# A change to a kernel

A Trainium2 kernel in raw Bass. Each change is traced through the code before it is run; then its result is given, and at the end why.

## The inputs

From the reference program:

~~~python
D_MODEL = 1024
BATCH = 1
SEQ = 2048
DEPTH = 1
GRID_W = 64
CTX_LEN = 256
D_MIX = D_MODEL
D_CONF = D_MIX // 4
D_SC = D_MIX // 4
GLA_HEADS = 4
GLA_DK = D_MIX // 4 // GLA_HEADS
GLA_DV = D_MIX // 2 // GLA_HEADS
GLA_RANK = 16
GLA_TAU = 16.0
GLA_CHUNK = 32
CONF_K = 31
SC_K = 3
N_EXPERTS = 16
EC_FACTOR = 2
D_EXPERT = D_MODEL
EPS = 1e-6
CONF_IN = 2 * D_CONF
GLA_QK = GLA_HEADS * GLA_DK
GLA_V = GLA_HEADS * GLA_DV
SC_IN = 3 * D_SC
OFF_Q = CONF_IN
OFF_K = OFF_Q + GLA_QK
OFF_V = OFF_K + GLA_QK
OFF_AF = OFF_V + GLA_V
OFF_AB = OFF_AF + GLA_RANK
OFF_R = OFF_AB + GLA_RANK
OFF_SC = OFF_R + GLA_V
D_IN = OFF_SC + SC_IN
SPLITS = [OFF_Q, OFF_K, OFF_V, OFF_AF, OFF_AB, OFF_R, OFF_SC]
kernel_name = 'hybrid_conformer_gla_shortconv_ec_moe_dit'
_drawn_inputs = setup_inputs
def setup_inputs(seed: int = 0) -> dict:
    key = jax.random.key(seed)
    ks = jax.random.split(key, 32)
    f32 = jnp.float32
    nrm = lambda k, shape, scale: jax.random.normal(k, shape, f32) * scale
    L = DEPTH
    return {
        'x': nrm(ks[0], (BATCH, SEQ, D_MODEL), 1.0),
        'c': nrm(ks[1], (BATCH, D_MODEL), 1.0),
        'ctx': nrm(ks[2], (BATCH, CTX_LEN, D_MODEL), 1.0),
        'c_ctx': nrm(ks[3], (D_MODEL,), 1.0),
        'ada_w': nrm(ks[4], (L, D_MODEL, 6 * D_MODEL), 0.5 * D_MODEL ** -0.5),
        'ada_b': nrm(ks[5], (L, 6 * D_MODEL), 0.02),
        'norm1_w': 1.0 + nrm(ks[6], (L, D_MODEL), 0.02),
        'norm2_w': 1.0 + nrm(ks[7], (L, D_MODEL), 0.02),
        'w_in': nrm(ks[8], (L, D_MODEL, D_IN), D_MODEL ** -0.5),
        'conf_dw_w': nrm(ks[9], (L, CONF_K, D_CONF), CONF_K ** -0.5),
        'conf_dw_b': nrm(ks[10], (L, D_CONF), 0.02),
        'conf_ln_w': 1.0 + nrm(ks[11], (L, D_CONF), 0.02),
        'conf_ln_b': nrm(ks[12], (L, D_CONF), 0.02),
        'gla_wa_f': nrm(ks[13], (L, GLA_RANK, GLA_QK), GLA_RANK ** -0.5),
        'gla_ba_f': nrm(ks[14], (L, GLA_QK), 0.02),
        'gla_wa_b': nrm(ks[15], (L, GLA_RANK, GLA_QK), GLA_RANK ** -0.5),
        'gla_ba_b': nrm(ks[16], (L, GLA_QK), 0.02),
        'gla_gn_w': 1.0 + nrm(ks[17], (L, GLA_V), 0.02),
        'sc_w': nrm(ks[18], (L, SC_K, D_SC), SC_K ** -0.5),
        'sc_b': nrm(ks[19], (L, D_SC), 0.02),
        'w_out': nrm(ks[20], (L, D_MIX, D_MODEL), D_MIX ** -0.5),
        'router_w': nrm(ks[21], (L, D_MODEL, N_EXPERTS), D_MODEL ** -0.5),
        'exp_w1': nrm(ks[22], (L, N_EXPERTS, D_MODEL, D_EXPERT), D_MODEL ** -0.5),
        'exp_w3': nrm(ks[23], (L, N_EXPERTS, D_MODEL, D_EXPERT), D_MODEL ** -0.5),
        'exp_w2': nrm(ks[24], (L, N_EXPERTS, D_EXPERT, D_MODEL), D_EXPERT ** -0.5),
        'final_norm_w': 1.0 + nrm(ks[25], (D_MODEL,), 0.02),
    }
def setup_inputs(seed=0):
    import zlib
    import numpy as np
    out = dict(_drawn_inputs(seed))
    spreads = {}
    factors = {'ctx': 6.679,
     'c_ctx': 8.0,
     'norm1_w': 6.098,
     'norm2_w': 23.129,
     'conf_dw_b': 64.0,
     'conf_ln_w': 200.0,
     'conf_ln_b': 200.0,
     'gla_wa_f': 3.759,
     'gla_ba_f': 64.0,
     'gla_wa_b': 2.969,
     'gla_ba_b': 64.0,
     'gla_gn_w': 64.0,
     'sc_b': 64.0,
     'final_norm_w': 22.204}
    for name, (base, spread) in spreads.items():
        noise = np.random.default_rng([zlib.crc32(name.encode()), seed]).standard_normal(out[name].shape)
        drawn = base * np.exp(spread * noise) if base else spread * noise
        out[name] = __import__('jax').numpy.asarray(drawn.astype(out[name].dtype))
    for name, factor in factors.items():
        out[name] = (out[name] * factor).astype(out[name].dtype)
    return out
~~~

## The kernel

This version passes the check below. Parts that the changes do not touch are left out, as marked.

~~~python
import math
from contextlib import ExitStack
import concourse.bass as bass
from concourse import mybir
F32 = mybir.dt.float32
F32R = mybir.dt.float32r
BF16 = mybir.dt.bfloat16
F16 = mybir.dt.float16
I32 = mybir.dt.int32
U32 = mybir.dt.uint32
ALU = mybir.AluOpType
ACT = mybir.ActivationFunctionType
AX = mybir.AxisListType
P = 128
D = 1024
KD = D // P
# ... lines 17 to 19 left out
NT = L // P
# ... lines 21 to 34 left out
NE = 16
# ... lines 36 to 59 left out
def rsqrt(nc, link, y, x, t):
    link(nc.vector.tensor_scalar(y.bitcast(I32), x.bitcast(I32), 1, None, ALU.logical_shift_right))
    link(nc.vector.tensor_scalar(y.bitcast(I32), y.bitcast(I32), -1.0, float(0x5F3759DF), ALU.mult, ALU.add))
    for _ in range(3):
        link(nc.vector.tensor_tensor(t, y, y, ALU.mult))
        link(nc.vector.scalar_tensor_tensor(t, t, -0.5, x, ALU.mult, ALU.mult))
        link(nc.vector.scalar_tensor_tensor(y, t, 1.5, y, ALU.add, ALU.mult))
def phase_project(nc, v, sem, block, low, top, tail):
# ... lines 68 to 144 left out
    with ExitStack() as st:
# ... lines 146 to 186 left out
        bank, (zb, bvk, bu, bsf, bsb) = v.bank[0:NBANK], v.bank[NBANK:8]
        tpb = [zb, bvk, bu, bsf]
        S = {n: sem("b_" + n) for n in (
# ... lines 190 to 192 left out
            "logits_ready", "head_exps", "head_products", "v_turned",
# ... lines 194 to 209 left out
      "k_read": (S["k_read"], NJ), "o_read": (S["o_read"], 4 * HEADS),
                  "logits_ready": (S["logits_ready"], NJ)}
# ... lines 212 to 216 left out
        def wait(eng, s, value):
            if value > 0:
                eng.wait_ge(S[s], value)
# ... lines 220 to 261 left out
        def back_step(dve, g, k):
# ... lines 263 to 265 left out
            nc.vector.scalar_tensor_tensor(v.state[g][B, c, :], v.state[g][B, c + 1, :], v.pair_decay[B, g, c:c + 1],
                                           v.state[g][B, c, :], ALU.mult, ALU.add).then_inc(backward[g], 1)
        @block.sync
        def _(sp):
# ... lines 270 to 275 left out
            def gate_weights(h):
                if h >= 2:
                    sp.wait_ge(S["logits_ready"], 5 * (h - 1))
# ... lines 279 to 284 left out
            def part_loads(j):
# ... lines 286 to 296 left out
                wait(sp, "logits_ready", j)
# ... lines 298 to 401 left out
        def _(pool):
# ... lines 403 to 414 left out
            pool.memset(v.ident[:, :], 0.0).then_inc(S["constants_set"], 1)
# ... lines 416 to 419 left out
            pool.affine_select(out=v.ident[:, :], in_=v.ident[:, :], compare_op=ALU.not_equal, fill=1.0,
# ... lines 421 to 443 left out
        def _(act):
            def split(i):
# ... lines 446 to 449 left out
                nc.scalar.activation(weights_of(i)[0][:, :, 0:m], raw_of(i)[:, :, 0:m], ACT.Copy).then_inc(S["w_hi_ready"], 1)
            def evict(u):
# ... lines 452 to 457 left out
                if kind == "g":
                    wait(act, "tap_added", CONF_K * g_tiles.index(i))
                    nc.scalar.activation(zbuf[:, n * NB:(n + 1) * NB], src, ACT.Copy).then_inc(S["act_read"], 1)
# ... lines 461 to 467 left out
                nc.scalar.activation(stage[slot_of[u]][0:m, 0:w], src,
                                     ACT.Silu if kind == "r" else ACT.Copy).then_inc(S["act_read"], 1)
            def logs(j):
                w = span(j)[1]
                act.wait_ge(S["logits_ready"], j + 1)
# ... lines 473 to 479 left out
            def value_rows(j):
# ... lines 481 to 484 left out
                nc.scalar.activation(vtok[:, 0:np_, :], bvk[:, 0:np_ * P], ACT.Copy).then_inc(S["v_read"], 1)
# ... lines 486 to 510 left out
            def key_rows(j):
# ... lines 512 to 514 left out
                nc.scalar.activation(ktok[:, 0:np_, :], bvk[:, 0:np_ * P], ACT.Copy).then_inc(S["k_read"], 1)
            def early_scores(j):
# ... lines 517 to 519 left out
                nc.scalar.activation(pt[:, :, :], bsf[:, :].rearrange("p (j i) -> p j i", i=P), ACT.Copy
                                     ).then_inc(S["early_copied"], 1)
            def update(j):
# ... lines 523 to 525 left out
                nc.scalar.activation(ust[B, 0:np_, :], bu[B, 0:np_ * P], ACT.Copy).then_inc(S["u_read"], 1)
            def outputs(j):
# ... lines 528 to 530 left out
                nc.scalar.activation(ost[:, :], bsf[:, :], ACT.Copy).then_inc(S["o_read"], 1)
# ... lines 532 to 543 left out
            def normal(i):
                act.wait_ge(S["roots_ready"], i // 2 + 1)
                nc.scalar.activation(xb[i % NX][:, :], xb[i % NX][:, :], ACT.Copy, scale=rst[:, i:i + 1]
# ... lines 547 to 607 left out
        def _(dve):
# ... lines 609 to 622 left out
            def deferred(d):
# ... lines 624 to 636 left out
                nc.vector.scalar_tensor_tensor(to, xb[d % 5][:, :], col, to, ALU.mult, ALU.add).then_inc(S["piece_added"], 1)
# ... lines 638 to 640 left out
            def rows():
                dve.wait_ge(S["rows_loaded"], 48)
                dve.wait_ge(S["mods_turned"], 1)
                nc.vector.tensor_tensor(m16[:, :], bsf[0:16, 0:P], a16[:, :], ALU.add).then_inc(S["rows_ready"], 1)
                nc.vector.tensor_tensor(m8, bsf[0:8, P:2 * P], a8, ALU.add).then_inc(S["rows_link"], 1)
                dve.wait_ge(S["rows_link"], 1)
                nc.vector.scalar_tensor_tensor(m8, m8, 1.0, n8, ALU.add, ALU.mult).then_inc(S["rows_ready"], 1)
            def masks(j):
# ... lines 649 to 654 left out
                nc.vector.scalar_tensor_tensor(pt[:, :, :], v.ident[:, :].unsqueeze(1).to_broadcast(wide), 1.0, pt[:, :, :],
                                               ALU.add, ALU.mult).then_inc(S["masked"], 1)
            def decays(j):
# ... lines 658 to 665 left out
                nc.vector.tensor_tensor_scan(bs[F, 0:w], begin[F, 0:w], ke[F, 0:w], 0.0, ALU.mult, ALU.add)
                nc.vector.tensor_tensor_scan(bs[B, 0:w][:, ::-1], begin[B, 0:w], ke[B, 0:w][:, ::-1], 0.0,
                                             ALU.mult, ALU.add).then_inc(S["head_products"], 1)
# ... lines 669 to 679 left out
                nc.vector.tensor_tensor(gsum[:, 0:np_], end2[:, :, 0], end2[:, :, 1], ALU.add).then_inc(S["head_products"], 1)
# ... lines 681 to 711 left out
            def forward(j):
# ... lines 713 to 718 left out
                for t in range(nf):
# ... lines 720 to 722 left out
                    else:
                        of = t - 1 if t else (1 if c0 == 2 else 3)
                        nc.vector.scalar_tensor_tensor(ust[F, t, :], ust[F, of, :], v.pair_decay[F, h, c0 + t:c0 + t + 1],
                                                       bu[F, t * P:(t + 1) * P], ALU.mult, ALU.add
                                                       ).then_inc(S["forward_ready"], 1)
            def tap(ch, k):
# ... lines 729 to 732 left out
                if k == 0:
                    dve.wait_ge(S["z_ready"], 4 * (ch + 1))
                    wait(dve, "conv_stored", 16 * ch)
                    nc.vector.tensor_scalar(acc[:, :], zbuf[:, :], wcol, v.vcol[:, R_DWB + ch:R_DWB + ch + 1],
                                            ALU.mult, ALU.add).then_inc(S["tap_added"], 1)
# ... lines 738 to 740 left out
                nc.vector.scalar_tensor_tensor(a3[:, :, lo:hi], z3[:, :, lo + s:hi + s], wcol,
                                               a3[:, :, lo:hi], ALU.mult, ALU.add).then_inc(S["tap_added"], 1)
# ... lines 743 to 756 left out
            link(nc.vector.tensor_scalar(st2, st1, 1.0, None, ALU.add))
# ... lines 758 to 764 left out
            for g in range(4):
                nc.vector.tensor_copy(pick2[32 * g:32 * g + 32, :], v.ident[32 * g:32 * g + 32, 32 * g:32 * g + 2]
# ... lines 767 to 775 left out
            link(nc.vector.tensor_tensor(modt, bvk[:, 0:32].rearrange("p (j s) -> p s j", s=2),
                                         v.vcol[:, R_AB:R_AB + 16].unsqueeze(1).to_broadcast([P, 2, 16]), ALU.add))
            link(nc.vector.tensor_copy(v.shift1[:, :, :], modt[:, :, 0:8]))
            nc.vector.scalar_tensor_tensor(v.scale1[:, :, :], modt[:, :, 8:16], 1.0,
                                           v.vcol[:, R_N1:R_N1 + 8].unsqueeze(1).to_broadcast([P, 2, 8]),
                                           ALU.add, ALU.mult).then_inc(S["mod_ready"], 1)
# ... lines 782 to 825 left out
        def _(pe):
# ... lines 827 to 842 left out
            def turn_rows(n):
# ... lines 844 to 847 left out
                for t, i in enumerate(groups[g]):
                    last = nc.tensor.transpose(tpb[n % 4][:, t * P:(t + 1) * P], xb[i % NX][:, k * P:(k + 1) * P],
                                               v.ident[:, :])
# ... lines 851 to 879 left out
            def logits(j):
# ... lines 881 to 886 left out
                nc.tensor.matmul(zb[:, 0:w], wab[:, h % 2, :], af[:, 0:w], start=True, stop=True
                                 ).then_inc(S["logits_ready"], 1)
            def turn(src, j, signal):
                for t in range(span(j)[1] // P):
                    last = nc.tensor.transpose(bvk[:, t * P:(t + 1) * P], src[:, t * P:(t + 1) * P], v.ident[:, :])
# ... lines 892 to 927 left out
            nc.tensor.transpose(bu[:, 0:2 * KD], crow, v.ident[0:2 * KD, 0:2 * KD]).then_inc(S["c_turned"], 1)
# ... lines 929 to 935 left out
            nc.tensor.transpose(zb[:, 0:NVR], vrow[0:NVR, :], v.ident[0:NVR, 0:NVR]).then_inc(S["vectors_turned"], 1)
# ... lines 937 to 939 left out
            for u in range(NSLOT):
                if u in (17, 19, 21):
                    sum_pieces((u - 17) // 2)
                if u == 22:
                    pe.wait_ge(S["mods_read"], 1)
                    nc.tensor.transpose(bsf[0:16, 0:P], mcol[:, 0:16], v.ident[:, :])
                    nc.tensor.transpose(bsf[0:8, P:2 * P], mcol[:, 16:24], v.ident[:, :]).then_inc(S["mods_turned"], 1)
# ... lines 947 to 968 left out
def tail_stage(nc, v, sem, low, high):
    NBK, TILES = L // NB, NB // P
    HALF = D // 2
    NQ = 2 * NT
# ... lines 973 to 976 left out
        def take(name, shape, dt=F32):
            tile = nc.alloc_sbuf_tensor_at(name, shape, dt, offset=at[0])
            at[0] += -(-math.prod(shape[1:]) * 4 // 32) * 32
            return tile
        return take, at
    if True:
        AREA = KD * NB * 4
        def area(n, part):
            return place(low + (4 * part + n) * AREA)[0]
        cat = [area(0, i)(f"cat{i}", [P, KD, NB]) for i in range(2)]
        take = area(0, 1)
        sr_first, scu_first = [take(f"srf{i}", [P, NB]) for i in range(2)], take("scuf", [P, 3, NB + 2])
        wo_hi, wo_lo = ([area(1 + i, part)(f"{n}{i}", [P, 4, D], F32R) for i in range(2)]
                        for part, n in enumerate(("wo_hi", "wo_lo")))
        raw = [area(1 + i, 1)(f"wo_raw{i}", [P, 4, D]) for i in range(2)]
        take = area(3, 0)
        ct_hi = [take(f"ct_hi{i}", [P, KD, P], F32R) for i in range(2)]
        ct_lo = [take(f"ct_lo{i}", [P, KD, P], F32R) for i in range(2)]
        take = area(3, 1)
        mb, h2t = take("mb", [P, 3, D]), take("h2t", [P, KD, P])
        take, at = place(high + HEADS * (L // P + 2) * DV * 4)
        qp = [take(f"qp{i}", [P, NB]) for i in range(2)]
        sq, rs = [take(f"sq{i}", [P, NB]) for i in range(2)], [take(f"rs{i}", [P, NB]) for i in range(2)]
        ones = take("ones", [P, P])
        sr = [take(f"sr{i}", [P, NB]) for i in range(2)]
        v.rows_at = at[0]
# ... lines 1003 to 1009 stand in the diff
        def gates_of(i):
            return (sr_first if i < HEADS else sr)[i % 2]
        def short_of(m):
            return scu_first if m < 2 else scu
        by, (bt, bl, bm, bi, bn) = v.bank[0:3], v.bank[3:8]
        S = {n: sem("d_" + n) for n in (
            "ones_set", "conv_loaded", "query_loaded0", "query_loaded1", "query_ahead0", "query_ahead1", "gate_loaded0", "gate_loaded1", "short_loaded",
            "w_loaded0", "w_loaded1", "w_hi_ready", "w_lo_ready",
            "mean_ready", "centred", "squares_ready", "squares_summed", "log_ready", "root_ready", "scaled",
            "inter_ready", "added", "gated", "silu_ready", "short_product", "short_link", "short_ready",
# ... lines 1020 to 1026 stand in the diff
        def norm_bank(i):
            return bl if i < HEADS and i % 2 else bn
        def query_of(i):
            return sr[i % 2] if i in (2, 3) else qp[i % 2]
        def query_sem(i):
            return S[f"query_ahead{i % 2}"] if i in (2, 3) else S[f"query_loaded{i % 2}"]
        def done(eng, *names):
            for n in names:
                eng.wait_ge(*v.done[n])
        def stages_done(eng, r):
            for s, n in v.stage_done[r]:
                eng.wait_ge(s, n)
        def wait(eng, s, value):
            if value > 0:
                eng.wait_ge(S[s], value)
        def mixing(q):
            n, k = q // 8 + 1, q % 8
            return [(n, k)] if n < NBK else []
        def block_in(sp, n):
            if n >= 2:
                sp.wait_ge(S["cat_lo_ready"], TILES * (n - 1))
            if n == 1:
                sp.wait_ge(S["gated"], HEADS)
                sp.wait_ge(S["short_ready"], 2)
            wait(sp, "centred", n)
            for ch in range(2):
# ... lines 1053 to 1075 left out
                r = OFF_SC + j * DCONF + ch * P
                sp.dma_start(short_of(m)[:, j, to:to + hi - lo], v.uT[r:r + P, LC + lo:LC + hi]
                             ).then_inc(S["short_loaded"], 16)
        def sync_ahead(sp, r):
            if r == 2:
                done(sp, "area2")
                block_in(sp, 0)
                for i in range(HEADS):
                    query_in(sp, i)
                stages_done(sp, 2)
                gate_in(sp, 0)
                gate_in(sp, 1)
            if r == 4:
                stages_done(sp, 4)
                short_in(sp, 0)
            if r == 5:
                short_in(sp, 1)
            if r == 7:
                gate_in(sp, 2)
                gate_in(sp, 3)
        def sync_body(sp):
            done(sp, "multiplied", "rows_stored")
            block_in(sp, 1)
            sp.dma_start(mb[:, :, :], v.modrows.rearrange("(j n) -> j n", n=D).partition_broadcast(P)
                         ).then_inc(S["mods_loaded"], 16)
            query_in(sp, HEADS)
# ... lines 1102 to 1108 stand in the diff
                    query_in(sp, HEADS * n + 1)
                short_in(sp, 2 * n)
                gate_in(sp, HEADS * n)
                gate_in(sp, HEADS * n + 1)
                if n > 1:
                    block_in(sp, n)
                query_in(sp, HEADS * n + 2)
                short_in(sp, 2 * n + 1)
                query_in(sp, HEADS * n + 3)
                gate_in(sp, HEADS * n + 2)
                gate_in(sp, HEADS * n + 3)
            sp.wait_ge(S["recycled"], 1)
            sp.wait_ge(S["gated"], HEADS * NBK)
            v.route.gate_loads(sp)
            sp.wait_ge(S["y_ready"], NQ)
            v.route.first_expert(sp)
            sp.wait_ge(S["aff_ready"], NT)
            v.route.weights_out(sp)
        def pool_ahead(pool, r):
            if r == 0:
                done(pool, "logits_ready")
                pool.memset(ones[:, :], 1.0).then_inc(S["ones_set"], 1)
            if r in (4, 6):
                done(pool, f"area{r}")
                i = r // 2 - 2
                pool.dma_start(raw[i][:, :, :], v.w_out[0, 4 * i * P:4 * (i + 1) * P, :].rearrange("(k p) n -> p k n", p=P)
                               ).then_inc(S[f"w_loaded{i}"], 16)
        def pool_body(pool):
            def x_in(t):
                if t >= 2:
                    pool.wait_ge(S[f"x2_stored{t % 2}"], 16 * (t // 2))
                pool.dma_start(xt[t % 2][:, :], v.x[0, t * P:(t + 1) * P, :]).then_inc(S[f"x_loaded{t % 2}"], 16)
            def store(t):
                pool.wait_ge(S["x2_ready"], 2 * t + 2)
                pool.dma_start(v.x2d[t * P:(t + 1) * P, :], xt[t % 2][:, :]).then_inc(S[f"x2_stored{t % 2}"], 16)
                pool.wait_ge(S["h2_ready"], t + 1)
# ... lines 1145 to 1150 stand in the diff
                store(t)
                if t + 2 < NT:
                    x_in(t + 2)
                if t == 2:
                    pool.wait_ge(S["left"], 4)
                    v.recycle()
                    pool.sem_inc(S["recycled"], 1)
                if t == NT - 4:
                    pool.wait_ge(S["gated"], HEADS * NBK)
                    v.route.masks(pool)
                if t == NT - 3:
                    v.route.tables(pool)
            for i in range(2):
                pool.wait_ge(S[f"x2_stored{i}"], 8 * NT)
                pool.wait_ge(S[f"h2_stored{i}"], 8 * NT)
        def pe_mean(pe, n):
            pe.wait_ge(S["conv_loaded"], 32 * (n + 1))
            wait(pe, "log_ready", 5 * (n - 1) + 1)
            for ch in range(2):
                last = nc.tensor.matmul(bm[:, :], ones[:, :], cat[n % 2][:, ch, :], start=(ch == 0), stop=(ch == 1))
            last.then_inc(S["mean_ready"], 1)
        def pe_spread(pe, n):
            pe.wait_ge(S["centred"], n + 1)
            for ch in range(2):
                pe.wait_ge(S["squares_ready"], 6 * n + ch + 1)
# ... lines 1176 to 1212 left out
                pe_inter(pe, 2)
                pe_inter(pe, 3)
            if r in (5, 6):
                pe_norm(pe, 2 * (r - 5))
                pe_norm(pe, 2 * (r - 5) + 1)
        def tensor_body(pe):
            def multiply(q):
                t, half = divmod(q, 2)
                if half == 0:
                    pe.wait_ge(S["cat_lo_ready"], t + 1)
                wait(pe, "y_read", q - 2)
                c = slice(half * HALF, (half + 1) * HALF)
                for k in range(KD):
                    if t == 0:
                        pe.wait_ge(S["w_lo_ready"], k + 1)
                    last = mm3(nc, by[q % 3][:, :], ct_hi[t % 2][:, k, :], ct_lo[t % 2][:, k, :],
                               wo_hi[k // 4][:, k % 4, c], wo_lo[k // 4][:, k % 4, c], start=(k == 0), stop=(k == KD - 1))
                last.then_inc(S["y_ready"], 1)
            def turn(t, b):
                pe.wait_ge(S["h2_ready"], t + 1)
                apart = t == NT - 1 and b == 1
                if not apart:
                    wait(pe, "turn_read", 2 * t + b)
                for j in range(4):
                    k = 4 * b + j
# ... lines 1238 to 1263 stand in the diff
                    pe.wait_ge(S["recycled"], 1)
                    pe.wait_ge(S["gated"], HEADS * NBK)
                for _ in range({NQ - 1: 4, NQ: 1, NQ + 2: 3}.get(q, 0)):
                    v.route.gate(pe, n_gate)
                    n_gate += 1
            pe.wait_ge(S["aff_ready"], NT // 2)
            pe.wait_ge(S["y_read"], NQ - 2)
            v.route.turn_weights(pe, 0)
            for _ in range(4):
                v.route.gate(pe, n_gate)
                n_gate += 1
            pe.wait_ge(S["aff_ready"], NT)
            v.route.turn_weights(pe, 1)
            v.route.n_gate = n_gate
        def w_high(act, k):
            act.wait_ge(S[f"w_loaded{k // 4}"], 16)
            nc.scalar.activation(wo_hi[k // 4][:, k % 4, :], raw[k // 4][:, k % 4, :], ACT.Copy).then_inc(S["w_hi_ready"], 1)
        def act_square(act, n, s):
            wait(act, "squares_summed", 6 * n + s - 1)
            if s < 2:
                act.wait_ge(S["centred"], n + 1)
            else:
                act.wait_ge(S["added"], HEADS * n + s - 1)
            nc.scalar.activation(sq[s % 2][:, :], cat[n % 2][:, s, :], ACT.Square).then_inc(S["squares_ready"], 1)
        def act_root(act, n, r):
# ... lines 1289 to 1329 left out
                act_root(act, 0, 1)
                act_root(act, 0, 2)
                w_high(act, 3)
            if r == 7:
                act_root(act, 0, 3)
                act_root(act, 0, 4)
                w_high(act, 4)
        def scalar_body(act):
            def cat_hi(t):
                wait(act, "y_ready", 2 * (t - 1))
                if t % TILES == 0:
                    n = t // TILES
                    act.wait_ge(S["gated"], HEADS * (n + 1))
                    act.wait_ge(S["silu_ready"], 2 * (n + 1))
                    act.wait_ge(S["short_ready"], 2 * (n + 1))
                nc.scalar.activation(ct_hi[t % 2][:, :, :], cat[t // TILES % 2][:, :, cols(t)], ACT.Copy
                                     ).then_inc(S["cat_hi_ready"], 1)
            def row_root(t):
                c = slice(t, t + 1)
                act.wait_ge(S["x2_ready"], 2 * t + 2)
                nc.scalar.activation(h2[t % 2][:, :], xt[t % 2][:, :], ACT.Square, accum_out=ssq[:, c]
                                     ).then_inc(S["row_squares"], 1)
                act.wait_ge(S["row_squares"], t + 1)
                nc.scalar.activation(lns[:, c], ssq[:, c], ACT.Ln, bias=v.epsc[:, :], scale=1.0 / D
                                     ).then_inc(S["row_log"], 1)
                act.wait_ge(S["row_log"], t + 1)
# ... lines 1356 to 1365 stand in the diff
                                     accum_out=esum[:, t:t + 1]).then_inc(S["exp_ready"], 1)
            done(act, "multiplied")
            act.sem_inc(S["left"], 1)
            cat_hi(0)
# ... lines 1370 to 1383 stand in the diff
                    cat_hi((q + 1) // 2)
                if q == NQ - 6:
                    act.wait_ge(S["recycled"], 1)
                    act.wait_ge(S["gated"], HEADS * NBK)
                    v.route.wide_silu(act)
        def w_low(dve, k):
            dve.wait_ge(S["w_hi_ready"], k + 1)
            nc.vector.tensor_tensor(wo_lo[k // 4][:, k % 4, :], raw[k // 4][:, k % 4, :], wo_hi[k // 4][:, k % 4, :],
                                    ALU.subtract).then_inc(S["w_lo_ready"], 1)
        def dve_centre(dve, n):
            dve.wait_ge(S["mean_ready"], n + 1)
            z = cat[n % 2][:, 0:2, :]
            nc.vector.scalar_tensor_tensor(z, bm[:, :].unsqueeze(1).to_broadcast([P, 2, NB]), -1.0 / DCONF, z,
                                           ALU.mult, ALU.add).then_inc(S["centred"], 1)
        def dve_add(dve, i):
            n, h = divmod(i, HEADS)
            dve.wait_ge(S["inter_ready"], i + 1)
            dve.wait_ge(o_loaded[h], 16 * (n + 1))
            o = cat[n % 2][:, 2 + h, :]
            nc.vector.tensor_tensor(o, o, inter_bank(i)[:, :], ALU.add).then_inc(S["added"], 1)
        def dve_scale_conv(dve, n):
            dve.wait_ge(S["root_ready"], 5 * n + 1)
            z = cat[n % 2][:, 0:2, :]
            nc.vector.tensor_tensor(z, z, rs[5 * n % 2][:, :].unsqueeze(1).to_broadcast([P, 2, NB]), ALU.mult
                                    ).then_inc(S["scaled"], 1)
        def dve_gate(dve, i):
# ... lines 1410 to 1423 left out
        def dve_short(dve, m):
# ... lines 1425 to 1433 left out
            dve_short_link(dve, nc.vector.tensor_scalar(y, z[:, 1:NB + 1], w(1), v.vcol[:, R_SCB + ch:R_SCB + ch + 1],
                                               ALU.mult, ALU.add))
            dve_short_link(dve, nc.vector.scalar_tensor_tensor(y[:, lo:], z[:, lo:NB], w(0), y[:, lo:], ALU.mult, ALU.add))
            dve_short_link(dve, nc.vector.scalar_tensor_tensor(y[:, :hi - 2], z[:, 2:hi], w(2), y[:, :hi - 2],
                                                      ALU.mult, ALU.add))
# ... lines 1439 to 1477 left out
        def vector_body(dve):
# ... lines 1479 to 1482 left out
            def result(q):
# ... lines 1484 to 1487 left out
                    dve.wait_ge(S["mods_loaded"], 16)
                if half == 0 and t >= 2:
                    dve.wait_ge(S[f"h2_stored{t % 2}"], 16 * (t // 2))
                    dve.wait_ge(S["turned"], 2 * (t - 1))
                y = h2[t % 2][:, c]
                nc.vector.tensor_tensor(y, by[q % 3][:, :], mb[:, 0, c], ALU.mult).then_inc(S["y_read"], 1)
                dve.wait_ge(S["y_read"], q + 1)
                if half == 0:
                    dve.wait_ge(S[f"x_loaded{t % 2}"], 16 * (t // 2 + 1))
                nc.vector.tensor_tensor(xt[t % 2][:, c], xt[t % 2][:, c], y, ALU.add).then_inc(S["x2_ready"], 1)
            def normal(t):
                dve.wait_ge(S["row_root"], t + 1)
                nc.vector.scalar_tensor_tensor(h2[t % 2][:, :], xt[t % 2][:, :], rst[:, t:t + 1], mb[:, 2, :],
                                               ALU.mult, ALU.mult).then_inc(S["h2_link"], 1)
                dve.wait_ge(S["h2_link"], t + 1)
                nc.vector.tensor_tensor(h2[t % 2][:, :], h2[t % 2][:, :], mb[:, 1, :], ALU.add).then_inc(S["h2_ready"], 1)
            def soft_max(t):
                dve.wait_ge(S["logits_ready"], t + 1)
                nc.vector.tensor_reduce(nmax[:, t:t + 1], bl[:, 0:NE], AX.X, ALU.max, negate=True
                                        ).then_inc(S["max_ready"], 1)
            def normalise(t):
                dve.wait_ge(S["exp_ready"], t + 1)
                nc.vector.reciprocal(erec[:, t:t + 1], esum[:, t:t + 1]).then_inc(S["soft_link"], 1)
                dve.wait_ge(S["soft_link"], t + 1)
                nc.vector.tensor_scalar(v.aff[:, t, :], v.aff[:, t, :], erec[:, t:t + 1], None, ALU.mult
# ... lines 1513 to 1527 stand in the diff
                    normal((q - 2) // 2)
                if q % 2 and (q + 1) // 2 < NT:
                    cat_lo((q + 1) // 2)
                if q == NQ - 2:
                    dve.wait_ge(S["recycled"], 1)
                    v.route.same_masks(dve)
            dve.wait_ge(S["aff_ready"], NT)
        def emit(block):
            block.gpsimd(pool_body)
            block.sync(sync_body)
            block.tensor(tensor_body)
            block.scalar(scalar_body)
            block.vector(vector_body)
        t = Env()
        t.sync_ahead, t.pool_ahead, t.tensor_ahead, t.scalar_ahead, t.vector_ahead, t.emit = (
            sync_ahead, pool_ahead, tensor_ahead, scalar_ahead, vector_ahead, emit)
        return t
def route_stage(nc, v, sem, low, high):
    SUB = 16
    GE = 8
    FAR = 4096
    HALF_WAY = 24576.0
    ROUNDS, EXACT = 15, 11
    GATES = 2
    TD = 7
    def place(start):
        at = [start]
        def take(name, shape, dt=F32, size=4):
            tile = nc.alloc_sbuf_tensor_at(name, shape, dt, offset=at[0])
            at[0] += -(-math.prod(shape[1:]) * size // 32) * 32
            return tile
        return take, at
    if True:
        AREA = KD * NB * 4
        take, at = place(high)
# ... lines 1563 to 1567 left out
        onesb, before, far = (take(n, [P, P], BF16, 2) for n in ("onesb", "before", "far"))
        begin = take("r_begin", [P, NE, NT], BF16, 2)
# ... lines 1570 to 1576 left out
        take, at = place(v.short_at)
        afft, over, thr_wide = take("afft", [P, 2 * P]), take("over", [P, 3, 2 * P], BF16, 2), take("thr_wide", [P, P])
        above, eq, cum_above, cum_eq = (take(n, [P, NE, NT], BF16, 2) for n in ("above", "eq", "cum_above", "cum_eq"))
        assert at[0] <= v.short_at + 3 * (NB + 2) * 4
        take, at = place(low + 6 * AREA + 4096 * 1)
        hot_high, hot_low, hot_token = (take(n, [P, 2 * NT, SUB, GE], F16, 2) for n in ("hot_high", "hot_low", "hot_token"))
        slot_above, slot = take("slot_above", [P, NE, NT]), take("slot", [P, NE, NT])
        high16, low16 = take("high16", [P, NT, NE], F16, 2), take("low16", [P, NT, NE], F16, 2)
# ... lines 1585 to 1588 left out
        S = {n: sem("r_" + n) for n in (
            "apart_ready", "row_ready", "quarter_ready", "steps_made", "mask8_ready", "scan_set", "steps_set", "lanes_ready",
            "before_ready", "far_ready", "same_ready",
            "aff_turned", "aff_stored", "silu_ready", "bias_loaded", "parts_counted", "counts_summed", "thr_spread", "thr_turned",
            "masks_ready", "scans_ready", "above_ranked", "ties_ranked", "above_read", "hot_low_ready", "low_weighted",
            "tokens_placed", "hot_high_ready", "blocks_ready", "found_ready", "list_ready", "gate_ready",
# ... lines 1595 to 1600 left out
        def ranked(bank):
            return bank[:, 0:NT * NE].rearrange("p (e t) -> p e t", t=NT)
# ... lines 1603 to 1638 left out
        def wide_silu(act):
            nc.scalar.activation(silu_c[:, :, :], v.scol[:, :, 0:1].to_broadcast([P, KD, P]), ACT.Copy
                                 ).then_inc(S["silu_ready"], 1)
            nc.scalar.activation(far[:, :], v.ident[:, :], ACT.Copy, scale=float(-FAR)).then_inc(S["far_ready"], 1)
        def same_masks(dve):
            dve.wait_ge(S["apart_ready"], 1)
            nc.vector.tensor_scalar(apart8[:, :], apart[:, :], GE - 1, None, ALU.bitwise_and).then_inc(S["mask8_ready"], 1)
            nc.vector.tensor_scalar(apart[:, :], apart[:, :], NE - 1, None, ALU.bitwise_and).then_inc(S["mask8_ready"], 1)
# ... lines 1647 to 1652 left out
        def turn_weights(pe, i):
            nc.tensor.transpose((bthr, beq)[i][:, 0:P],
                                v.aff[:, 8 * i:8 * i + 8, :].rearrange("p t e -> p (t e)"), v.ident[:, :]
# ... lines 1656 to 1666 left out
        def emit(block):
            @block.tensor
            def _(pe):
                pe.wait_ge(S["same_ready"], 1)
                n_gate = route.n_gate
# ... lines 1672 to 1681 left out
                nc.tensor.transpose(bthr[:, 0:P], thr_wide[:, :], v.ident[:, :]).then_inc(S["thr_turned"], 1)
# ... lines 1683 to 1685 left out
                nc.tensor.matmul(babove[:, 0:NT * NE], before[:, :], above[:, :, :], start=True, stop=False)
                nc.tensor.matmul(babove[:, 0:NT * NE], far[:, :], above[:, :, :], start=False, stop=False)
                pe.wait_ge(S["masks_ready"], 2)
                nc.tensor.matmul(beq[:, 0:NT * NE], before[:, :], eq[:, :, :], start=True, stop=False)
                nc.tensor.matmul(beq[:, 0:NT * NE], far[:, :], eq[:, :, :], start=False, stop=False)
# ... lines 1691 to 1693 left out
                nc.tensor.matmul(beq[:, 0:NT * NE], onesb[:, :], cum_above[:, :, NT - 1:NT].to_broadcast([P, NE, NT]),
# ... lines 1695 to 1712 left out
                for s in range(2):
                    r = slice(s * 64, s * 64 + 64)
                    for b in range(SUB):
                        last = nc.tensor.matmul((btok, bcnt)[s][:, 0:NE].rearrange("p (g e) -> p g e", e=GE),
# ... lines 1717 to 1720 left out
            def _(act):
# ... lines 1722 to 1729 left out
                nc.scalar.activation(slot_above[:, :, :], ranked(babove), ACT.Copy).then_inc(S["above_read"], 1)
                act.wait_ge(S["steps_set"], 3)
                for t in range(TD, NT):
                    if t == TD or t % 4 == 0:
                        act.wait_ge(S["hot_low_ready"], t // 4 + 1)
                    nc.scalar.activation(hot_token[:, 2 * t:2 * t + 2, :, :], hot_low[:, 2 * t:2 * t + 2, :, :], ACT.Copy,
                                         scale=token[:, t:t + 1]).then_inc(S["tokens_placed"], 1)
            @block.vector
            def _(dve):
# ... lines 1739 to 1747 left out
                for i in range(ROUNDS):
                    tried = cand[:, :] if i else steps_of[:, 0, :]
                    dve.wait_ge(S["steps_made"], i + 2)
                    for j in range(3):
                        nc.vector.tensor_scalar(over[:, j, :], afft[:, :], tried[:, j + 1:j + 2].bitcast(F32), None,
                                                ALU.is_ge, ALU.add, accum_out=part_count[:, j:j + 1]
# ... lines 1754 to 1760 left out
                    if i < EXACT:
                        link(nc.vector.tensor_scalar(cand[:, :], base[:, :], inc[:, 0:1], None, ALU.add))
                    else:
                        link(nc.vector.tensor_scalar(step[:, :], inc[:, 0:1], 0.0, None, ALU.add))
# ... lines 1765 to 1767 left out
                least = bthr[:, 0:NE].unsqueeze(2).to_broadcast([P, NE, NT])
# ... lines 1769 to 1774 left out
                for i, (src, cum) in enumerate(((above, cum_above), (eq, cum_eq))):
                    dve.wait_ge(S["masks_ready"], i + 1)
                    nc.vector.tensor_tensor_scan(flat(cum[:, :, :]), flat(begin[:, :, :]), flat(src[:, :, :]), 0.0,
                                                 ALU.mult, ALU.add).then_inc(S["scans_ready"], 1)
# ... lines 1779 to 1782 left out
                link(nc.vector.tensor_scalar(high16[:, :, :], token_major, HALF_WAY - (SUB - 1) / 2, None, ALU.add))
                link(nc.vector.scalar_tensor_tensor(low16[:, :, :], token_major, HALF_WAY, high16[:, :, :],
                                                    ALU.add, ALU.subtract))
# ... lines 1786 to 1806 left out
                def gate_rows(i):
                    c = slice(i * 512, (i + 1) * 512)
                    return nc.vector.tensor_tensor(v.gate2[:, c], bgate[i][:, :], bias2[:, c], ALU.add)
                gate_rows(0)
                dve.wait_ge(S["list_ready"], 1)
                for s, bank in enumerate((btok, bcnt)):
                    nc.vector.tensor_scalar(v.gidx[s][:, :], bank[:, 0:1], 0.0, None, ALU.add
                                            ).then_inc(v.s_gather_index, 1)
                for s, bank in enumerate((btok, bcnt)):
                    nc.vector.tensor_copy(v.tok[:, :, s], bank[:, 0:NE])
                link(gate_rows(1))
        route = Env()
        route.gate_loads, route.first_expert, route.weights_out, route.masks, route.tables = (
            gate_loads, first_expert, weights_out, masks, tables)
        route.wide_silu, route.same_masks, route.turn_weights, route.gate, route.emit = (
            wide_silu, same_masks, turn_weights, gate, emit)
        return route
# ... lines 1824 to 1833 left out
def phase_experts(nc, v, sem, block, start):
    NI, NR = 24, 4
    FD = KD
    with ExitStack() as st:
# ... lines 1838 to 1855 left out
        gates = [sb(f"gates{i}", [P, NE]) for i in range(2)]
# ... lines 1857 to 1864 left out
        S = {n: sem("e_" + n) for n in (
            "w_hi_ready", "w_lo_ready", "item_multiplied", "silu_ready", "hidden_ready", "hidden_hi_ready",
            "hidden_lo_ready", "turned", "x_hi_ready", "x_lo_ready", "y_ready", "gathered0", "gathered1",
            "scattered0", "scattered1", "scatter_over", "gates_loaded0", "gates_loaded1", "scatter_index_ready",
            "pause_set", "carried", "weight_loaded", "squares_ready", "row_ready", "rows_stored", "sum_ready",
            "row_log_ready", "row_root_ready", "last_summed", "picked_ready", "picked_stored", "dve_link")}
# ... lines 1871 to 1874 left out
        def wait(eng, s, value):
            if not isinstance(value, int) or value > 0:
                eng.wait_ge(s, value)
# ... lines 1878 to 1893 left out
        def loop(eng, body):
            body(0, True, False)
            with eng.Fori(1, NE - 1) as e:
                body(e, False, False)
            body(NE - 1, False, True)
        if True:
            @block.sync
            def _(sp):
                with sp.Fori(1, NE) as e:
# ... lines 1903 to 1906 left out
                sp.wait_ge(S["scatter_over"], NE - 1)
                for g, (first, end) in enumerate(ROW_GROUPS):
                    if g:
                        sp.wait_ge(S["w_lo_ready"], (NE - 1) * NI + last_item[RAW_ORDER[g - 1]] + 1)
# ... lines 1911 to 1917 left out
            def _(pool):
                def carry(n):
                    wait(pool, S["carried"], n)
                    pool.tensor_tensor(pause[:, 1:2], pause[:, 0:1], pause[:, 0:1], ALU.add).then_inc(S["carried"], 1)
# ... lines 1922 to 1947 left out
                def scatter(s):
                    pool.indirect_dma_start(out=v.x2d, out_offset=bass.IndirectOffsetOnAxis(ap=sidx[s][:, :], axis=0),
                                            in_=yo[s][:, :], in_offset=None, compute_op=ALU.add
# ... lines 1951 to 1959 left out
                pool.wait_ge(S["x_lo_ready"], 4 * NE)
# ... lines 1961 to 1972 left out
            def _(pe):
                def turn(e, j):
# ... lines 1975 to 1978 left out
                    for k in range(4):
                        last = nc.tensor.transpose(bt[j % 2][:, k * P:(k + 1) * P],
                                                   xs[s][:, (k0 + k) * P:(k0 + k + 1) * P], v.ident[:, :])
# ... lines 1982 to 2027 left out
            def _(act):
                def split(e, n):
# ... lines 2030 to 2033 left out
                    nc.scalar.activation(item_dst(shi, n), item_src(n), ACT.Copy).then_inc(S["w_hi_ready"], 1)
# ... lines 2035 to 2037 left out
                def hid_hi(e, f):
                    act.wait_ge(S["hidden_ready"], e * FD + (f + 1))
                    nc.scalar.activation(ht_hi[:, f, :], hft[f % 2][:, :], ACT.Copy).then_inc(S["hidden_hi_ready"], 1)
                def tok_hi(e, j):
                    s, k0 = j // 2, 4 * (j % 2)
                    act.wait_ge(S["turned"], e * 4 + (j + 1))
                    nc.scalar.activation(xt_hi[:, k0:k0 + 4, s * P:(s + 1) * P],
                                         bt[j % 2][:, :].rearrange("p (k c) -> p k c", c=P), ACT.Copy
# ... lines 2046 to 2109 left out
            def _(dve):
# ... lines 2111 to 2129 left out
                def index(dst, e, s, signal):
                    nc.vector.tensor_scalar(dst[s][:, :], v.tok[:, :, s][:, bass.ds(e, 1)], 0.0, None, ALU.add
                                            ).then_inc(signal, 1)
                def roots(first, end):
                    c = slice(first, end)
                    dve.wait_ge(S["squares_ready"], end)
                    link(nc.vector.tensor_scalar(msq[:, c], ssq[:, c], 1.0 / D, EPS, ALU.mult, ALU.add))
# ... lines 2137 to 2145 left out
                def picked(s):
                    dve.wait_ge(S["last_summed"], s + 1)
                    dve.wait_ge(S["scatter_over"], NE - 1)
                    dve.wait_ge(S["gathered%d" % s], 16 * NE + 16)
                    dve.wait_ge(S["gates_loaded%d" % s], 16 * NE)
                    for half in range(2):
                        w = slice(half * 512, (half + 1) * 512)
                        nc.vector.scalar_tensor_tensor(yo[s][:, w], by[2 * s + half][:, :],
                                                       gates[s][:, NE - 1:NE], v.gate2[:, w],
                                                       ALU.mult, ALU.mult).then_inc(S["y_ready"], 1)
                    dve.wait_ge(S["y_ready"], 4 * (NE - 1) + 2 * s + 2)
                    nc.vector.tensor_tensor(yo[s][:, :], yo[s][:, :], xs[s][:, :], ALU.add).then_inc(S["sum_ready"], 1)
# ... lines 2158 to 2225 left out
def trunk_kernel(nc, v):
# ... lines 2227 to 2229 left out
    v.aff_rows = v.accT[0:NE, :].rearrange("a (b e) -> (a b) e", e=NE)
# ... lines 2231 to 2233 left out
    with ExitStack() as keep:
        sb, ps = alloc(nc, keep)
        v.ident = sb("ident", [P, P])
# ... lines 2237 to 2241 left out
        v.aff = sb("aff", [P, NT, NE])
        v.tok = sb("tok", [P, NE, 2])
        low = nc.sbuf_base
        with nc.Block() as block:
            with ExitStack() as hst:
# ... lines 2247 to 2257 left out
                def recycle():
# ... lines 2259 to 2261 left out
                    v.route = route_stage(nc, v, sem, low, high)
# ... lines 2263 to 2270 left out
                v.route.emit(block)
            phase_experts(nc, v, sem, block, low + D * 4 + len(RAW_ORDER) * KD * 512 * 4)
_INS = ['x', 'c', 'ctx', 'c_ctx', 'ada_w', 'ada_b', 'norm1_w', 'norm2_w', 'w_in', 'conf_dw_w', 'conf_dw_b',
        'conf_ln_w', 'conf_ln_b', 'gla_wa_f', 'gla_ba_f', 'gla_wa_b', 'gla_ba_b', 'gla_gn_w', 'sc_w', 'sc_b',
        'w_out', 'router_w', 'exp_w1', 'exp_w3', 'exp_w2', 'final_norm_w']
# ... lines 2276 to 2298 left out
~~~

## The check

Each version is built for the chip and then run in the instruction-level simulator with its race detector on. The run must end, and the outputs must be finite and agree with the reference within bounds. A version can fail by a data race, a semaphore race, a deadlock, NaN or inf, wrong values, a read of memory that it has not written, or a refusal by the build. The simulator fills memory that was never written with NaN and refuses most reads of bytes that still belong to an earlier tile.

## Change 1, to the kernel above

~~~diff
--- before.py
+++ after.py
@@ -1003,7 +1003,8 @@
         xt, h2 = [take(f"xt{i}", [P, D]) for i in range(2)], [take(f"h2{i}", [P, D]) for i in range(2)]
         v.short_at = at[0]
         scu = take("scu", [P, 3, NB + 2])
-        rw = take("rw", [P, KD, NE])
+        rw, sel = take("rw", [P, KD, 32]), take("sel", [P, NE])
+        pieces = take("pieces", [P, P])
         ssq, lns, rst = (take("o_" + n, [P, NT]) for n in ("ssq", "lns", "rst"))
         nmax, esum, erec = (take("o_" + n, [P, NT]) for n in ("nmax", "esum", "erec"))
         assert at[0] <= nc.sbuf_usable_end
@@ -1020,7 +1021,8 @@
             "mods_loaded", "router_loaded", "x_loaded0", "x_loaded1",
             "cat_hi_ready", "cat_lo_ready", "y_ready", "y_read", "x2_ready", "row_squares", "row_log", "row_root",
             "h2_link", "h2_ready", "x2_stored0", "x2_stored1", "h2_stored0", "h2_stored1", "turned", "turn_read",
-            "logits_ready", "max_ready", "exp_ready", "soft_link", "aff_ready", "left", "recycled")}
+            "logits_ready", "max_ready", "exp_ready", "soft_link", "aff_ready", "left", "recycled",
+            "router_cleared", "sel_ready", "pieces_ready", "pieces_read")}
         o_loaded = [sem(f"d_o{h}") for h in range(HEADS)]
         def inter_bank(i):
             return bt if i < HEADS and i % 2 else bi
@@ -1102,7 +1104,8 @@
             query_in(sp, HEADS + 1)
             stages_done(sp, 8)
             sp.sem_inc(S["left"], 1)
-            sp.dma_start(rw[:, :, :], v.router_w[0].rearrange("(k p) e -> p k e", p=P)).then_inc(S["router_loaded"], 16)
+            sp.wait_ge(S["router_cleared"], 1)
+            sp.dma_start(rw[:, :, 0:NE], v.router_w[0].rearrange("(k p) e -> p k e", p=P)).then_inc(S["router_loaded"], 16)
             for n in range(1, NBK):
                 if n > 1:
                     query_in(sp, HEADS * n)
@@ -1145,6 +1148,7 @@
                 pool.dma_start(v.h2d[t * P:(t + 1) * P, :], h2[t % 2][:, :]).then_inc(S[f"h2_stored{t % 2}"], 16)
             done(pool, "multiplied")
             stages_done(pool, 8)
+            pool.memset(rw[:, :, :], 0.0).then_inc(S["router_cleared"], 1)
             x_in(0)
             x_in(1)
             for t in range(NT):
@@ -1238,26 +1242,38 @@
                     last = nc.tensor.transpose((bi if apart else bt)[:, j * P:(j + 1) * P],
                                                h2[t % 2][:, k * P:(k + 1) * P], v.ident[:, :])
                 last.then_inc(S["turned"], 1)
-            def route(t):
+            def route_pieces(t):
                 pe.wait_ge(S["turn_read"], 2 * t + 2)
                 if t == 0:
                     pe.wait_ge(S["router_loaded"], 16)
+                for k in range(KD):
+                    g = k % 4
+                    last = nc.tensor.matmul(bl[32 * g:32 * g + 32, P:2 * P], rw[:, k, :], h2t[:, k, :],
+                                            start=(k < 4), stop=(k >= 4))
+                last.then_inc(S["pieces_ready"], 1)
+            def route_sum(t):
+                if t == 0:
+                    pe.wait_ge(S["sel_ready"], 1)
+                pe.wait_ge(S["pieces_read"], t + 1)
                 wait(pe, "exp_ready", t)
-                for k in range(KD):
-                    last = nc.tensor.matmul(bl[:, 0:NE], h2t[:, k, :], rw[:, k, :], start=(k == 0), stop=(k == KD - 1))
-                last.then_inc(S["logits_ready"], 1)
+                nc.tensor.matmul(bl[:, 0:NE], pieces[:, :], sel[:, :], start=True, stop=True
+                                 ).then_inc(S["logits_ready"], 1)
             done(pe, "act_read", "z_ready", "a_ready")
             pe.sem_inc(S["left"], 1)
             n_gate = 0
             for q in range(NQ + 6):
                 if q < NQ:
                     multiply(q)
+                if q % 2 == 0 and q < NQ and 0 <= (q - 6) // 2 < NT:
+                    route_sum((q - 6) // 2)
                 if q % 2 and 0 <= (q - 5) // 2 < NT:
-                    route((q - 5) // 2)
+                    route_pieces((q - 5) // 2)
                 if q % 2 and 0 <= (q - 3) // 2 < NT:
                     turn((q - 3) // 2, 0)
                 if q % 2 == 0 and 0 <= (q - 4) // 2 < NT:
                     turn((q - 4) // 2, 1)
+                if q % 2 == 0 and q >= NQ and 0 <= (q - 6) // 2 < NT:
+                    route_sum((q - 6) // 2)
                 for n, k in mixing(q):
                     pe_mix(pe, n, k)
                 if q == NQ - 1:
@@ -1356,10 +1372,14 @@
                 nc.scalar.activation(rst[:, c], lns[:, c], ACT.Exp, scale=-0.5).then_inc(S["row_root"], 1)
             def turned(t, b):
                 act.wait_ge(S["turned"], 2 * t + b + 1)
-                wait(act, "logits_ready", t)
+                wait(act, "pieces_ready", t)
                 apart = t == NT - 1 and b == 1
                 nc.scalar.activation(h2t[:, 4 * b:4 * b + 4, :], (bi if apart else bt)[:, :].rearrange(
                     "p (k c) -> p k c", c=P), ACT.Copy).then_inc(S["turn_read"], 1)
+            def copy_pieces(t):
+                act.wait_ge(S["pieces_ready"], t + 1)
+                wait(act, "logits_ready", t)
+                nc.scalar.activation(pieces[:, :], bl[:, P:2 * P], ACT.Copy).then_inc(S["pieces_read"], 1)
             def expo(t):
                 act.wait_ge(S["max_ready"], t + 1)
                 nc.scalar.activation(v.aff[:, t, :], bl[:, 0:NE], ACT.Exp, bias=nmax[:, t:t + 1],
@@ -1370,14 +1390,16 @@
             for k in range(5, 8):
                 w_high(act, k)
             for q in range(NQ + 7):
+                if q % 2 == 0 and 0 <= (q - 6) // 2 < NT:
+                    copy_pieces((q - 6) // 2)
                 if q % 2 == 0 and 0 <= (q - 2) // 2 < NT:
                     row_root((q - 2) // 2)
                 if q % 2 == 0 and 0 <= (q - 4) // 2 < NT:
                     turned((q - 4) // 2, 0)
                 if q % 2 and 0 <= (q - 5) // 2 < NT:
                     turned((q - 5) // 2, 1)
-                if q % 2 == 0 and 0 <= (q - 6) // 2 < NT:
-                    expo((q - 6) // 2)
+                if q % 2 and 0 <= (q - 7) // 2 < NT:
+                    expo((q - 7) // 2)
                 for n, k in mixing(q):
                     act_mix(act, n, k)
                 if q % 2 == 1 and (q + 1) // 2 < NT:
@@ -1513,15 +1535,17 @@
                                         ).then_inc(S["aff_ready"], 1)
             dve.sem_inc(S["left"], 1)
             cat_lo(0)
+            nc.vector.tensor_reduce(sel[:, :], v.ident[:, :].rearrange("p (g c) -> p c g", c=32)[:, 0:NE, :], AX.X, ALU.add
+                                    ).then_inc(S["sel_ready"], 1)
             for k in range(5, 8):
                 w_low(dve, k)
             for q in range(NQ + 8):
                 if 0 <= q - 1 < NQ:
                     result(q - 1)
-                if q % 2 == 0 and 0 <= (q - 6) // 2 < NT:
-                    soft_max((q - 6) // 2)
                 if q % 2 and 0 <= (q - 7) // 2 < NT:
-                    normalise((q - 7) // 2)
+                    soft_max((q - 7) // 2)
+                if q % 2 == 0 and 0 <= (q - 8) // 2 < NT:
+                    normalise((q - 8) // 2)
                 for n, k in mixing(q):
                     dve_mix(dve, n, k)
                 if q % 2 == 0 and 0 <= (q - 2) // 2 < NT:
~~~

### Trace

1. The diff, in order.
- Tiles: `rw` widens to [P, KD, 32]; `sel` [P, NE] and `pieces` [P, P] are new.
- Semaphores: `router_cleared`, `sel_ready`, `pieces_ready` and `pieces_read` are new.
- Sync: waits for `router_cleared`, then loads `rw[:, :, 0:NE]`.
- Pool: memsets `rw` before `x_in(0)`.
- PE: `route` splits into `route_pieces` (bank `bl`, columns 128 to 255, four quadrants) and `route_sum` (`bl`, columns 0 to 15). The wait on `exp_ready` goes with the sum.
- ACT: `turned` now waits on `pieces_ready`; `copy_pieces` is new; `expo` moves from q=2t+6 to q=2t+7.
- DVE: builds `sel`; `soft_max` moves to q=2t+7 and `normalise` to q=2t+8.

2. Space. `rw` goes from 8·16·4 = 512 to 1024 bytes, `sel` adds 64 and `pieces` adds 512, so growth is 1088 bytes per partition. The base `high` is not printed, so the total cannot be formed. `v.short_at` and `scu` precede these tiles, so the route stage's tiles asserted to fit inside `scu` do not move.

3. Is every byte of `rw` written before it is read? Pool memsets all 32 columns and signals. Sync waits for 1, then the DMA writes columns 0 to 15 and adds 16 to `router_loaded`. PE waits for 16 at t=0. Columns 16 to 31 hold the zero, ordered through the same chain. Pool reaches the memset after `multiplied` and `stages_done(pool, 8)`, and sync does not hold back either of those. No hole.

4. Is the arithmetic right? The stationary `rw[:, k, :]` is [128, 32] and the moving `h2t[:, k, :]` is [128, 128], so the output is [32, 128] at partitions 32g. That is a column tile at 0, 32, 64 or 96, which is legal. For g=0, k=0 starts and k=4 accumulates; likewise k=3 and k=7 for g=3. The Trainium skill's PSUM page says a start clears bits only over the bank and the quadrants written, so k=1 in quadrant 1 leaves quadrant 0's bits set for k=4.
`sel[p, e]` sums `ident[p, 32g+e]` over g: 1 where p mod 32 equals e. The sum matmul gives token by expert, [128, 16]. Rows 16 to 31 of each quadrant have zero in `sel` and finite zero in `pieces`. Values agree with the old sum.

5. Is `sel` ready? DVE writes it after `cat_lo(0)`, and PE waits for `sel_ready` 1 before the first sum. `pieces`: `copy_pieces(t)` waits for `logits_ready` t, so the sum of t-1 has read the old contents, and the sum of t waits for `pieces_read` t+1. `h2t`: `turned(t, b)` waits for `pieces_ready` t, so the products of t-1 have read it. All close.

6. Do the loops end? For t=0: pieces at PE q=5, copy at ACT q=6, sum at PE q=6, max at DVE q=7, exponent at ACT q=7, normalise at DVE q=8. For t=15: 35, 36, 36, 37, 37, 38, inside limits 38, 39 and 40 (exclusive) with NQ=32. `route_sum(t)` waits for `exp_ready` t, made by `expo(t-1)` at ACT q=2t+5, ahead of `copy_pieces(t)`. At q=2t+6 `multiply` needs `cat_lo(t+3)`, issued by DVE at q=2t+5 with its high part from ACT in the same trip. No cycle appears.

7. Bank `bl` now holds two things. Is PE's next write of pieces ordered after the readers of the logits? The old `route(t+1)` waited for `exp_ready` t+1, hence after `soft_max(t)` and `expo(t)`. `route_pieces(t+1)` has only `pe.wait_ge(S["turn_read"], 2 * t + 2)` with t+1 substituted: 2t+4.
Increment 2t+4 comes from `turned(t+1, 1)`. On ACT at q=2t+7 that call stands before `expo((q - 7) // 2)`, which is `expo(t)`. So the wait covers nothing of `expo(t)`.

8. Could another PE wait order it? Between `route_sum(t)` at q=2t+6 and `route_pieces(t+1)` at q=2t+7, PE runs `turn(t+1, 1)`, needing `h2_ready` t+2 from `normal(t+1)` at DVE q=2t+4, and `turn_read` 2t+3. Then `multiply(2t+7)` needs `y_read` 2t+5, from `result(2t+4)` at DVE q=2t+5. `soft_max(t)` sits at DVE q=2t+7, after all of these. The mix calls occur only for the blocks still to be mixed, none in the last trips. So neither `soft_max(t)` nor `expo(t)` is ordered before `route_pieces(t+1)`.

9. First trip with numbers, t=0: `route_sum(0)` writes `bl[:, 0:16]` and makes `logits_ready` 1; `route_pieces(1)` at q=7 waits for `turn_read` 4. DVE `soft_max(0)` and ACT `expo(0)` read `bl[:, 0:16]` at their q=7. Usually `multiply(7)` delays PE long enough, but no semaphore says so.
Late trip, t=13: q=33 is past NQ, so no `multiply` intervenes, only one gate call at q=32. `turn_read` 30 releases `route_pieces(14)` just as ACT goes from `turned(14, 1)` to `expo(13)`, so close timing is plausible there too.

10. Do disjoint columns save it? Columns 128 to 255 and 0 to 15 are one 2 KiB bank, and both cover all four quadrants. The PSUM page says a PE write against a ScalarE or VectorE read in one bank and quadrant collides even at disjoint columns, with wrong read data. The bytes of the logits are not overwritten, since a start clears only bits; the fault is the bank conflict.

11. The opposite direction: `copy_pieces(t)` reads `bl` while PE may run `turn` into `bt` or `multiply` into `by`; the next write to `bl` is the sum, gated by `pieces_read`. `soft_max(t)` precedes `expo(t)`, which precedes `copy_pieces(t+1)` on ACT. These close.

12. Weighing: values, initialisation and progress hold. The one open place is `route_pieces(t+1)` against `soft_max(t)` and `expo(t)` in bank `bl`, unordered on nearly every trip. A PSUM bank race report is the likely first failure; the remaining doubt is whether disjoint columns are reported when timing keeps them apart.

Verdict before the run: it fails with a data race (chance of passing: 17 in 100).

### Result

The version failed with a data race.

~~~text
PsumBankConflict: PSUM bank conflict (core 0): DVE READ(bank4) and the earlier PE WRITE(bank4) both use PSUM bank 4, partitions 0-31, and nothing orders them: the earlier instruction is PE instruction #3582 and engine DVE is only synchronized with PE instructions through #3553.
Prior Instruction I-8671 :  PE Matmult out=[dt.float32@bank4_set+128:[[512, 32], [1, 128]]] in=[dt.float32@h2t_66_set+512:[[1024, 128], [1, 128]], dt.float32@rw_81_set+128:[[256, 128], [1, 32]]] start_tensor_calc=False stop_tensor_calc=True tile_size=(128, 32) tile_position=(0, 0) 
Current Instruction I-10327 : DVE TensorReduce wait:S[d_logits_ready]>=1 out=[dt.float32@o_nmax_87_set:[[16, 128], [1, 1]]] in=[dt.float32@bank4_set:[[512, 128], [1, 16]]] op=AluOpType.max axis=AxisListType.X negate=True  update:S[d_max_ready]++1
~~~

## Trying a fix

Steps 7 to 10 found it. PE #3582, `h2t`+512 and `rw`+128, is the k=4 product of `route_pieces(1)`, while DVE is synchronized with PE only through #3553. The `exp_ready` wait must stand before the pieces, the first write into `bl`; there it covers the sum too.

~~~diff
--- before.py
+++ after.py
@@ -1245,4 +1245,5 @@
             def route_pieces(t):
                 pe.wait_ge(S["turn_read"], 2 * t + 2)
+                wait(pe, "exp_ready", t)
                 if t == 0:
                     pe.wait_ge(S["router_loaded"], 16)
@@ -1256,5 +1257,4 @@
                     pe.wait_ge(S["sel_ready"], 1)
                 pe.wait_ge(S["pieces_read"], t + 1)
-                wait(pe, "exp_ready", t)
                 nc.tensor.matmul(bl[:, 0:NE], pieces[:, :], sel[:, :], start=True, stop=True
                                  ).then_inc(S["logits_ready"], 1)
~~~

`expo(t)` follows `soft_max(t)` through `max_ready`, so `exp_ready` t+1 puts both reads before `route_pieces(t+1)`. Neither read needs PE's trip 2t+7: the sum, `turn(t+1, 1)` and `multiply(2t+6)` belong to trip 2t+6, so no cycle appears in the printed code. What remains is a fault hidden behind the first, most likely where left-out mixing or gate code uses the same banks in the last trips. That weighs less than the closed order. Chance of passing: 86 in 100.

The patched version passed the check.

The run confirms that moving the wait from the sum to the pieces removes the report and that the loops end; the patched version was not run on a chip. The patch cures the fault and gives up the overlap of the eight pieces products, and of the PE work behind them, with the maximum and exponent of the token tile before. The forecast's `multiply(2t+6)` does not exist from t=13 on, since 2t+6 is then at least NQ=32, which leaves its conclusion standing.

## Why change 1 failed

The deciding rule, from the Trainium skill's PSUM page and the message, goes by bank and quadrant, not by column. Before the change, `route(t)` had `wait(pe, "exp_ready", t)` ahead of its first write to `bl`, and that protected both readers. On a chip, harm comes wherever the two overlap: the page reports an error status and wrong read data even at disjoint columns.

The trace in hindsight. Steps 7 and 8 decided it, and step 9's first trip is the reported pair.

Step 8 is false for the last trips, first in "Between `route_sum(t)` at q=2t+6 and `route_pieces(t+1)` at q=2t+7, PE runs `turn(t+1, 1)`". For t=13 and 14, q is 32 and 34, at least NQ=32, and the sum is issued after that turn. For the same two t there is no `multiply(2t+7)`, as step 9 says for t=13, and at t=14 the turn is `apart` and does not wait for `turn_read`. The finding is unaffected.

Step 9's "Usually `multiply(7)` delays PE long enough" did not hold in the run: the message names the PE write as the earlier of the two accesses.

The doubt in step 12 about disjoint columns is settled: the checker reports them. The closings of steps 3 to 6 on `rw`, the arithmetic, `sel` and progress are borne out by the patched version, which keeps those lines except for the moved wait; it also shows that the space, whose total step 2 left open, is enough. The late-trip overlap in step 9 was not run to a report.

To carry over. When a change adds a second region to a PSUM bank or splits one writer into two, check that the wait for the old readers stands before the first new write to the same bank and quadrant, even at other columns. A wait met by an instruction issued before the reader on that reader's queue does not cover the read.
